# A change to a kernel

A Trainium2 kernel in raw Bass. Each change is traced through the code before it is run; then its result is given, and at the end why.

## The inputs

From the reference program:

~~~python
D_MODEL = 1024
BATCH = 1
SEQ = 512
DEPTH = 1
N_META = 16
CHUNK = 128
PAD_FRONT = CHUNK - N_META
D_MIX = D_MODEL
RET_HEADS = 4
RET_DK = D_MIX // 2 // RET_HEADS
RET_DV = D_MIX // 2 // RET_HEADS
MLSTM_HEADS = 4
MLSTM_DH = D_MIX // 2 // MLSTM_HEADS
CONV_K = 5
N_EXPERTS = 16
EC_CAPACITY = 2
D_FF = 128 * ((8 * D_MODEL // 3 + 127) // 128)
ROPE_BASE = 10000.0
EPS = 1e-6
NEG = -1e30
RET_QK = RET_HEADS * RET_DK
RET_V = RET_HEADS * RET_DV
ML_W = MLSTM_HEADS * MLSTM_DH
N_GATES = 4 * MLSTM_HEADS
PROJ_SIZES = (RET_QK, RET_QK, RET_V, RET_V, ML_W, ML_W, ML_W, ML_W, N_GATES)
PROJ_COLS = sum(PROJ_SIZES)
SPLIT_AT = tuple(int(s) for s in np.cumsum(PROJ_SIZES)[:-1])
N_MEM = 256
SSD_D_INNER = D_MODEL
SSD_HEAD_DIM = 64
SSD_HEADS = SSD_D_INNER // SSD_HEAD_DIM
SSD_GROUPS = 4
SSD_HEADS_PER_GROUP = SSD_HEADS // SSD_GROUPS
SSD_STATE = 128
SSD_CONV = 4
SSD_CHUNK = 128
SSD_CONV_DIM = SSD_D_INNER + 2 * SSD_GROUPS * SSD_STATE
DIL_HEADS_PER_GROUP = 4
def setup_inputs(seed=0):
    out = dict(first_inputs(seed))
    for name, value in second_inputs(seed + 1).items():
        if name != "x":
            out[name + "_2"] = value
    return out
def setup_inputs(seed=0):
    import zlib
    import numpy as np
    out = dict(_drawn_inputs(seed))
    spreads = {}
    factors = {'conv_b': 3.337,
     'dil_q_norm_w_2': 6.268,
     'dil_k_norm_w_2': 6.015,
     'mem_norm_w_2': 5.351,
     'mem_q_norm_w_2': 7.268,
     'mem_k_norm_w_2': 5.875,
     'ssd_conv_b_2': 8.0,
     'ssd_d_2': 8.0,
     'ssd_norm_w_2': 5.457,
     'norm_ffn_w_2': 3.942}
    for name, (base, spread) in spreads.items():
        noise = np.random.default_rng([zlib.crc32(name.encode()), seed]).standard_normal(out[name].shape)
        drawn = base * np.exp(spread * noise) if base else spread * noise
        out[name] = jnp.asarray(drawn.astype(out[name].dtype))
    for name, factor in factors.items():
        out[name] = (out[name] * factor).astype(out[name].dtype)
    return out
~~~

## The kernel

This version passes the check below. Parts that the changes do not touch are left out, as marked.

~~~python
from contextlib import ExitStack, contextmanager
import concourse.bass as bass
from concourse import mybir
ALU = mybir.AluOpType
ACT = mybir.ActivationFunctionType
F32 = mybir.dt.float32
I32 = mybir.dt.int32
U32 = mybir.dt.uint32
F32R = mybir.dt.float32r
AX_X = mybir.AxisListType.X
P = 128
D = 1024
KD = D // P
SEQ = 512
META = 16
TOK = SEQ + META
# ... lines 17 to 19 left out
NT = SEQ // P
# ... lines 21 to 24 left out
HEADS = 4
# ... lines 26 to 39 left out
class Stage:
    def __init__(self, nc, name):
        self.nc, self.name, self.stack = nc, name, ExitStack()
# ... lines 43 to 47 left out
    def sb(self, name, shape, dt=F32, side="left"):
        return self.stack.enter_context(self.nc.sbuf_tensor(f"{self.name}_{name}", shape, dt, side=side))
    def ps(self, name, shape, dt=F32):
        return self.stack.enter_context(self.nc.psum_tensor(f"{self.name}_{name}", shape, dt))
    def sem(self, name):
        return self.nc.alloc_semaphore(f"{self.name}_{name}")
@contextmanager
def own_semaphores(nc):
    before = nc.snapshot_sems()
# ... lines 57 to 59 left out
class InOrder:
    def __init__(self, eng, sem):
        self.eng, self.sem, self.n = eng, sem, 0
# ... lines 63 to 79 left out
def normalise(nc, name, x, tiles, gain_col, ident, xT, gain_row=None, kept=None, feed=None, prime=False, loads=(), ahead=None):
# ... lines 81 to 200 left out
class Job:
    def __init__(self, kind, offset, width, emit, eng, col=0, rows=P, parts=1, tokens=SEQ, after=None,
                 store=None, follow=()):
        self.kind, self.offset, self.width, self.emit, self.eng = kind, offset, width, emit, eng
        self.col, self.rows, self.parts, self.tokens, self.after = col, rows, parts, tokens, after
        self.store, self.follow = store, follow
def token_jobs(tiles, width, emit, eng="act"):
# ... lines 208 to 220 left out
def project(nc, name, chunks, wide=256, k_max=KD):
# ... lines 222 to 224 left out
    place = []
# ... lines 226 to 229 left out
    with Stage(nc, name) as st:
        raw = st.sb("raw", [P, 2, k_max, wide])
# ... lines 232 to 234 left out
        raw_in = [st.sem("raw_in0"), st.sem("raw_in1")]
        high_done, low_done, product_done = st.sem("high_done"), st.sem("low_done"), st.sem("product_done")
# ... lines 237 to 306 left out
class Feed:
    def __init__(self, nc, st, name, chunks, banks=3, wide=256, k_max=KD, pause=(), lead=0):
        self.nc, self.chunks, self.banks = nc, chunks, banks
        self.jobs = [(c, job) for c, (_, _, js, *_) in enumerate(chunks) for job in js]
        self.first, self.last = {}, {}
        for n, (c, _) in enumerate(self.jobs):
            self.first.setdefault(c, n)
            self.last[c] = n
        counts = {"act": 0, "dve": 0}
        self.place, self.stores = [], {}
        for n, (_, job) in enumerate(self.jobs):
            counts[job.eng] += 1
            self.place.append((job.eng, counts[job.eng]))
            if job.store is not None:
                self.stores[n] = len(self.stores)
        self.sides = [c for c, chunk in enumerate(chunks) if len(chunk) > 3]
        self.lag = banks - 1
        self.lead, self.loaded = lead, set()
        self.when = [n + lead + banks * sum(1 for p in pause if p <= n) for n in range(len(self.jobs))]
        self.job_at = {t: n for n, t in enumerate(self.when)}
        self.n_chunks, self.ticks = len(chunks), self.when[-1] + banks + 3
        self.begin = self.end = 0
        self.at = {"pe": 0, "act": 0, "dve": 0, "pool": 0, "sp": 0}
        self.raw = st.sb(name + "_raw", [P, 2, k_max, wide])
        self.high = st.sb(name + "_high", [P, 2, k_max, wide], F32R)
        self.low = st.sb(name + "_low", [P, 2, k_max, wide], F32R)
        self.staging = st.sb(name + "_staging", [P, 4, max(wide, HALF)]) if self.stores else None
        self.side = st.sb(name + "_side", [P, 2, NT, wide]) if self.sides else None
        self.side_in = [st.sem(f"{name}_side_in{r}") for r in range(2)] if self.sides else []
        self.out = st.ps(name + "_out", [P, banks, 512])
        self.raw_in = [st.sem(f"{name}_raw_in{r}") for r in range(2)]
        self.high_done, self.low_done, self.product_done = (
            st.sem(f"{name}_{s}") for s in ("high_done", "low_done", "product_done"))
        self.taken = {"act": st.sem(name + "_taken_by_act"), "dve": st.sem(name + "_taken_by_dve")}
        self.stored = [st.sem(f"{name}_stored{r}") for r in range(4)] if self.stores else []
# ... lines 342 to 348 left out
    def share(self, engine, r, rounds):
        stop = self.begin + (self.end - self.begin) * (r + 1) // rounds
        now = range(self.at[engine], stop)
        self.at[engine] = max(self.at[engine], stop)
# ... lines 353 to 367 left out
        rows, width = (job.rows, job.width) if job.kind == "token" else (job.width, job.tokens)
        return self.staging[:rows, self.stores[n] % 4, 0:width]
    def first_loads(self, sp):
        for c in range(2):
            sp.dma_start(self.slot_of(self.raw, c), self.chunks[c][0]).then_inc(self.raw_in[c], 16)
            self.loaded.add(c)
    def sp(self, sp, r=0, rounds=1):
# ... lines 375 to 434 left out
        elif c in self.sides:
# ... lines 436 to 441 left out
    def follow(self, engine, which, t):
        for late in range(3):
# ... lines 444 to 474 left out
    def run(self, ticks=None, extra=None, last=None, first=None):
        self.allot(self.ticks if ticks is None else ticks)
        with self.nc.Block() as block:
            @block.sync
            def _(sp):
                if extra is not None:
                    extra(sp)
                self.sp(sp)
                if last is not None:
                    last(sp)
            @block.scalar
            def _(act):
                self.act(act)
            @block.vector
            def _(dve):
                if first is not None:
                    first(dve)
                self.dve(dve)
            @block.gpsimd
            def _(pool):
                self.pool(pool)
            @block.tensor
            def _(pe):
                self.pe(pe)
    def load(self, name, pairs, ticks, before=None):
# ... lines 500 to 508 left out
def split_of(st, name, shape, side="left"):
    return st.sb(name + "_high", shape, F32R, side=side), st.sb(name + "_low", shape, F32R, side=side)
def split_buffers(nc, name, pairs):
    with Stage(nc, name) as st:
        high_done, low_done = st.sem("high_done"), st.sem("low_done")
# ... lines 514 to 527 left out
    for c, i, rows, part in parts:
        order.issue(dve.bn_stats(stats[:rows, c, :], y[:rows, i, part]))
    order.settle()
    for c, i, rows, part in parts:
# ... lines 532 to 536 left out
    for c, i, rows, part in parts:
# ... lines 538 to 691 left out
def mlstm_gates(nc, io, cols, gates16, gates, ident, g_col, exp_col, scratch, feed):
    with Stage(nc, "mlg") as st:
# ... lines 694 to 696 left out
        run = st.sb("run", [HEADS, 2, TOK])
# ... lines 698 to 778 left out
def mlstm(nc, io, qk, v1, mo, y, g_col, exp_col, max_dram, feed, mo_last):
# ... lines 780 to 784 left out
    ring = 4
    W = P + 1
    with Stage(nc, "mls") as st:
        raw = st.sb("raw", [P, n_t, TOK])
# ... lines 789 to 806 left out
        def place(n):
            if n == 0:
                return mixed[:META, 1, W:2 * W]
            return mixed[:, (n - 1) // 3, (n - 1) % 3 * W:((n - 1) % 3 + 1) * W]
        with nc.Block() as block:
# ... lines 812 to 940 left out
            def _(pe):
                def score(h):
# ... lines 943 to 969 left out
def turn_rows(nc, name, x, tiles, ident, xT, k_tiles=KD, feed=None):
# ... lines 971 to 1018 left out
def route(nc, io, h, h_dram, u, u_dram, uT, w, ident, slot_gate, slot_tok, ring):
    n_t = len(ALL_TILES)
    with Stage(nc, "route") as st:
# ... lines 1022 to 1034 left out
        with nc.Block() as block:
# ... lines 1036 to 1046 left out
            def _(pe):
# ... lines 1048 to 1053 left out
                for i, rows, col in ALL_TILES:
                    at = 512 if i == NT else i * P
# ... lines 1056 to 1104 left out
FF_BLOCKS = [b for c in range(FF_N) for b in [("gate", c), ("up", c)] + ([("down", c - 2)] if c >= 2 else [])]
# ... lines 1106 to 1108 left out
class ExpertRing:
    def __init__(self, io, st):
        self.tensors = {
            "gate": io["w_gate"][0].rearrange("e (k p) f -> e p k f", p=P),
            "up": io["w_up"][0].rearrange("e (k p) f -> e p k f", p=P),
            "down": io["w_down"][0].rearrange("e (t p) d -> e p t d", p=P),
        }
        self.raw = st.sb("expert_raw", [P, FF_RING, KD * FF_CHUNK])
        self.high = st.sb("expert_high", [P, FF_RING, KD * FF_CHUNK], F32R)
        self.raw_in = [st.sem(f"expert_raw_in{s}") for s in range(FF_RING)]
        self.high_done = st.sem("expert_high_done")
    def shape_of(self, q):
        kind, c = FF_BLOCKS[q]
# ... lines 1122 to 1130 left out
    def load(self, sp, e, q):
        kind, c = FF_BLOCKS[q]
# ... lines 1133 to 1139 left out
    def first_loads(self, sp):
        for q in range(FF_RING):
            self.load(sp, 0, q)
def expert_ffn(nc, io, u_dram, slot_gate, slot_tok, ident, h_dram, ring):
    assert FF_NB % FF_RING == 0 and FF_N % 2 == 0
    per_slot = FF_NB // FF_RING
    at = {b: q for q, b in enumerate(FF_BLOCKS)}
    block_of, half_of, raw, high, raw_in, high_done = (
        ring.block_of, ring.half_of, ring.raw, ring.high, ring.raw_in, ring.high_done)
    with Stage(nc, "ffn") as st:
# ... lines 1150 to 1164 left out
        low_done, block_used = (st.sem(s) for s in ("low_done", "block_used"))
# ... lines 1166 to 1193 left out
        with nc.Block() as block:
# ... lines 1195 to 1229 left out
            def _(pe):
# ... lines 1231 to 1243 left out
                with pe.Fori(0, EXPERTS) as e:
# ... lines 1245 to 1264 left out
                    def down(c):
# ... lines 1266 to 1300 left out
            def _(act):
# ... lines 1302 to 1307 left out
                def expert(e, first=False):
                    for q in range(FF_NB):
                        if q >= FF_RING or not first:
                            act.wait_ge(block_used, e * FF_NB + q + 1)
                            act.wait_ge(raw_in[q % FF_RING], (e * per_slot + q // FF_RING) * 16 + 16)
                            for h in range(2):
                                act.copy(half_of(high, q, h), half_of(raw, q, h)).then_inc(high_done, 1)
                        if q == FF_RING - 1 and not first:
                            take_result(e - 1)
                        for step, c in follow_ups(q):
# ... lines 1318 to 1325 left out
                            else:
                                n = width // P * CAP
                                act.wait_ge(turn_done, e * FF_N + c + 3)
                                if c >= 2:
                                    act.wait_ge(block_used, used(e, "down", c - 2))
                                act.copy(t_high[:, s, 0:n], turn_p[:, turn_slot(c), 0:n]).then_inc(t_high_done, 1)
                def take_x(e, a):
                    act.wait_ge(x_turned, 2 * e + a + 3)
                    act.copy(x_part(x_high, a), x_turned_part()).then_inc(x_high_done, 1)
# ... lines 1335 to 1341 left out
            def _(dve):
                dve.sem_inc(hidden_done, 2)
                dve.sem_inc(t_low_done, 2)
                dve.sem_inc(low_done, 2 * FF_RING)
                def take_result(e):
                    dve.wait_ge(block_used, used(e, "down", FF_N - 1))
# ... lines 1348 to 1350 left out
                def expert(e, first=False):
                    for q in range(FF_NB):
                        for h in range(2):
                            dve.wait_ge(high_done, (e * FF_NB + q) * 2 + h + 1)
                            dve.tensor_tensor(half_of(low, q, h), half_of(raw, q, h),
                                              half_of(high, q, h).bitcast(F32), ALU.subtract).then_inc(low_done, 1)
# ... lines 1357 to 1384 left out
def first_block(nc, io, h, h_dram, ident, dbg=None):
# ... lines 1386 to 1390 left out
    with Stage(nc, "b1") as st:
# ... lines 1392 to 1398 left out
        with Stage(nc, "mix") as mx:
            uT = split_of(mx, "uT", [P, KD, TOK], side="right")
            rv = mx.sb("rv", [P, NT + 1, MIX])
            late = {}
# ... lines 1403 to 1449 left out
            def added(k0, source):
                chunks = []
                for n in range(D // 256):
                    cols_n = slice(n * 256, (n + 1) * 256)
                    def emit(nc, i, r, ps, cols_n=cols_n):
# ... lines 1455 to 1484 left out
            with Stage(nc, "ml") as s2:
# ... lines 1486 to 1490 left out
                with Stage(nc, "mlin") as s3:
                    late["gates16"] = s3.sb("gates16", [N_GATES, TOK])
                    gates = s3.sb("gates", [HEADS, 4, TOK])
                    with Stage(nc, "conv") as s4:
                        late["padded"] = s4.sb("padded", [P, 2, TOK + CONV_K - 1])
                        late["acc"] = s4.sb("acc", [P, 2, TOK])
                        def clear_pads(dve):
                            dve.memset(late["padded"][:, :, 0:2], 0.0).then_inc(pads, 1)
                            dve.memset(late["padded"][:, :, TOK + 2:TOK + 4], 0.0).then_inc(pads, 1)
# ... lines 1500 to 1522 left out
        with Stage(nc, "moe") as s1:
            ring = ExpertRing(io, s1)
# ... lines 1525 to 1539 left out
SSD_RATIO = SSD_HEADS // SSD_GROUPS
# ... lines 1541 to 1558 left out
PEER_HEADS = 8
PEER_KEYS = 128
PEER_TOP = 16
PEER_SLOTS = PEER_HEADS * PEER_TOP
# ... lines 1563 to 1568 left out
def rms_groups(nc, name, xs, groups, width, gain, feed=None):
# ... lines 1570 to 1704 left out
def ssd(nc, io, xbc, acum_dram, acum_col, x_dt, z, y, feed, z_end):
    ring = 2 * SSD_RATIO
    with Stage(nc, "ssd") as st:
        raw = st.sb("raw", [P, NT, SEQ])
# ... lines 1709 to 1718 left out
        with nc.Block() as block:
# ... lines 1720 to 1740 left out
            def _(act):
                for p in range(SSD_HEADS):
                    g = p // SSD_RATIO
                    if p % SSD_RATIO == 0:
                        if p:
                            act.wait_ge(weight_ready, NT * p)
                        for n in range(NT):
                            act.wait_ge(scored, g * NT + n + 1)
                            act.copy(raw[:, n, n * P:], scores[:, (g * NT + n) % 2, n * P:]).then_inc(raw_ready, 1)
# ... lines 1750 to 1802 left out
            def _(pe):
                def score(g):
# ... lines 1805 to 1890 left out
def attend(nc, name, units, ident, groups, wide, scale, s, pT, feed):
    n_u = len(units)
    rounds = n_u + 2
    with Stage(nc, name) as st:
# ... lines 1895 to 1902 left out
        with nc.Block() as block:
            @block.tensor
            def _(pe):
                def score(u):
# ... lines 1907 to 1943 left out
            def _(dve):
                order = InOrder(dve, dve_order)
                for u in range(rounds):
                    if u < n_u:
# ... lines 1948 to 1951 left out
                        now = s[u % 2][:, :, 0:w]
# ... lines 1953 to 1968 left out
            def _(act):
                for u in range(rounds):
                    if 1 <= u <= n_u:
# ... lines 1972 to 1974 left out
                        for g in range(groups):
                            m = v * groups + g
                            act.wait_ge(turn_done, m + 1)
                            act.copy(pT[v % 2][:, g, 0:w], turned[:, m % 2, 0:w]).then_inc(turn_out, 1)
                    if u < n_u:
# ... lines 1980 to 1983 left out
                        now = s[u % 2][:, :, 0:w]
# ... lines 1985 to 1993 left out
def best16(dve, order, rows, n):
    for vals, where, x in rows:
        if n:
            dve.wait_ge(order.sem, order.n - len(rows) + 1)
        if n == 0:
            order.issue(dve.max(vals[:, 0:8], x))
        elif n == 1:
            order.issue(dve.max_index(where[:, 0:8], vals[:, 0:8], x))
        elif n == 2:
            order.issue(dve.match_replace(x, vals[:, 0:8], x, -3.0e38))
        elif n == 3:
            order.issue(dve.max(vals[:, 8:16], x))
        else:
# ... lines 2007 to 2021 stand in the diff
            def emit(nc, ps):
                if c >= ring:
                    nc.scalar.wait_ge(scored, c - ring + 1)
                return nc.scalar.copy(qT[:, c % ring, :], ps)
            def score(nc):
                if c >= 2:
                    nc.tensor.wait_ge(sc_taken, c - 1)
                for i in range(NT):
                    last = nc.tensor.matmul(ps_scores[:, c % 2, i * P:(i + 1) * P], qT[:, c % ring, i * P:(i + 1) * P],
                                            keys[:, c, :], start=True, stop=True)
# ... lines 2032 to 2045 stand in the diff
        feed.allot(1)
# ... lines 2047 to 2053 stand in the diff
PEER_BLOCKS = 2 * PAIRS
PR_RAW = 3
G_TOK = 4
G_GROUPS = DTOK // G_TOK
G_BATCH = 16
G_BATCHES = DTOK // G_BATCH
# ... lines 2060 to 2065 stand in the diff
def peer_tables(inputs):
    import numpy as np
    down = np.asarray(inputs["peer_down_2"])[0].reshape(PEER_KEYS, PAIRS, 2, KD, P)
    up = np.asarray(inputs["peer_up_2"])[0].reshape(PEER_KEYS, PEER_KEYS, D)
    return {"peer_down_t": np.ascontiguousarray(down.transpose(1, 4, 2, 3, 0)),
            "peer_up_t": np.ascontiguousarray(up.swapaxes(0, 1))}
SEL_TILES = [DENSE] + list(range(DENSE))
def peer_plan():
    plan = [[] for _ in range(PEER_BLOCKS)]
    last = SEL_PIECES - 1
    sel = [(i, n) for i in range(NT) for n in range(SEL_PIECES)]
    finish = list(range(NT))
    groups = [(i, n) for i in range(DENSE) for n in range(P // G_TOK)]
    rows = [("dot", n) for n in range(PEER_SLOTS)] + [("coef", 0)] + [("acc", n) for n in range(PEER_SLOTS)]
    before = {"dot": ("finish", 0), "coef": ("dot", PEER_SLOTS - 1), "acc": ("coef", 0)}
    at = {}
    def place(b, task):
        plan[b].append(task)
        at[task] = b
    def placed_by(b, task):
        return task in at and at[task] <= b
# ... lines 2087 to 2093 stand in the diff
        while sel and budget > 0:
            i, n = sel[0]
            if i >= 2 and n >= 6 and not placed_by(b - 1, ("finish", i - 1)):
                break
            place(b, ("sel", *sel.pop(0)))
            budget -= SEL_COST[n]
            if group_ready(b) and many < most_groups:
                place(b, ("g", *groups.pop(0)))
                many += 1
        while group_ready(b) and many < most_groups:
            place(b, ("g", *groups.pop(0)))
            many += 1
        taken = 0
        most = 1 if sel else 3 if b < PAIRS else 2 + (b % 3 == 0)
        while rows and taken < most:
            kind, n = rows[0]
            if not placed_by(b if kind == "acc" else b - 2, before[kind]):
                break
            place(b, rows.pop(0))
            taken += 1
# ... lines 2114 to 2124 stand in the diff
        self.part = st.sb("part", [P, 2, H, T], U32)
        self.partf = st.sb("partf", [P, 2, H, T])
        self.picked = st.sb("picked", [P, 2, H, T])
        self.shift = st.sb("shift", [P, H, T])
        self.iota = st.sb("iota", [P, PEER_KEYS])
        self.total = st.sb("total", [P, H])
        self.gates = st.sb("gates", [P, 2, PEER_SLOTS])
        self.row_gates = st.sb("row_gates", [P, PEER_SLOTS])
        self.row_f = st.sb("row_f", [P, 2, PEER_SLOTS])
        self.iota_in = st.sem("iota_in")
# ... lines 2135 to 2140 stand in the diff
        if n == 0:
            v, ix = self.v[:, SEL_TILES[i], :, :], self.ix[:, SEL_TILES[i], :, :]
            order(dve.tensor_copy(self.ixf[:, :, :], ix))
            v4 = v.rearrange("p (h c) t -> p h c t", c=2)
            order(dve.tensor_tensor(cand[:, :, :, :], v4[:, :, 0, :].unsqueeze(3).broadcast_to([P, H, T, T]),
                                    v4[:, :, 1, :].unsqueeze(2).broadcast_to([P, H, T, T]), ALU.add))
        elif n < 6:
            best16(dve, order, [(top[:, i % 2, h, :], self.pos[:, h, :],
# ... lines 2149 to 2157 left out
        elif n < 13:
# ... lines 2159 to 2161 left out
            match = self.match[:, :].rearrange("p (h t a) -> p h t a", h=H, t=T)
# ... lines 2163 to 2182 left out
    def finish(self, i, turned):
        H, T, order, dve = PEER_HEADS, PEER_TOP, self.order, self.dve
        dve.wait_ge(self.exp_ready, i + 1)
        gates = self.row_gates[:, :] if i == 0 else self.gates[:, i % 2, :]
# ... lines 2187 to 2189 left out
        order(dve.tensor_reduce(self.total[:, :], t, AX_X, ALU.add))
        order(dve.reciprocal(self.total[:, :], self.total[:, :]))
# ... lines 2192 to 2221 stand in the diff
        staged = spread[:, 4 * D:8 * D].rearrange("p (s k t) -> p s k t", s=2, t=G_BATCH)
        g_tile = spread[:, 0:6 * D].rearrange("p (s n k t) -> p s n k t", s=2, n=G_BATCHES, k=G_KEYS)
        a_tile = spread[:, 6 * D:6 * D + 4 * DTOK].rearrange("p (s j t) -> p s j t", s=2, j=2)
        pairs_of = hn_high[:, :, :].rearrange("p k t -> p (k t)")
        c_high = pairs_of[:, 0:4 * DTOK].rearrange("p (s j t) -> p s j t", s=2, j=2)
        c_low = hn_low[:, :, :].rearrange("p k t -> p (k t)")[:, 0:4 * DTOK].rearrange(
# ... lines 2228 to 2234 stand in the diff
        turn_done, turn_taken, onehot_done, group_done, group_taken = (
            st.sem(x) for x in ("turn_done", "turn_taken", "onehot_done", "group_done", "group_taken"))
# ... lines 2237 to 2243 left out
        row_in = [st.sem(f"row_in{s}") for s in range(ROW_RING)]
        def groups_taken(engine, count):
            engine.wait_ge(group_taken, min(count, by_act))
            if count > by_act:
                engine.wait_ge(group_taken_dve, count - by_act)
# ... lines 2249 to 2251 left out
        def low_half(engine, q, half):
            cols = slice(half * D, (half + 1) * D)
# ... lines 2254 to 2262 stand in the diff
            else:
                engine.wait_ge(summed, q - PAIRS + 1)
# ... lines 2265 to 2283 stand in the diff
                                         io["peer_up_t"][2 * b:2 * b + 2].rearrange("j p d -> p j d")
                                         ).then_inc(raw_in[q % PR_RAW], 16)
                    b = q - 5
                    if 0 <= b < PAIRS:
                        sp.wait_ge(gelu_done, 2 * b + 2)
                        sp.dma_start(a_dram[b], gelu[:, b % 2, :, :].rearrange("p j t -> p (j t)")
# ... lines 2290 to 2317 left out
                sp.dma_start(h[:, 0:DENSE, :], h_dram.rearrange("t p d -> p t d")).then_inc(h_back, 16)
                sp.dma_start(out[DENSE * P:NT * P, :], h[:, DENSE, :]).then_inc(stored, 16)
# ... lines 2320 to 2324 left out
            def _(pool):
                def gather(n):
                    table, which = (io["peer_down_2"][0], 0) if n < PEER_SLOTS else (
                        io["peer_up_t"].rearrange("k p d -> (k p) d"), 1)
                    slot = n % PEER_SLOTS
                    if n == 0:
                        pool.wait_ge(select.selected, 1)
                        pool.tensor_copy(row_idx[:, :, :], select.row_f[:, :, :]).then_inc(idx_done, 1)
                        pool.wait_ge(idx_done, 1)
                    if n >= ROW_RING:
                        pool.wait_ge(row_used, n - ROW_RING + 1)
                    elif n == DENSE + 1:
                        pool.wait_ge(h_out, 16)
                    pool.indirect_dma_start(
                        rows[n % ROW_RING], None, table,
                        bass.IndirectOffsetOnAxis(ap=row_idx[:, which, slot:slot + 1], axis=0)
# ... lines 2341 to 2348 stand in the diff
                        pool.wait_ge(a_in[b % 2], 16 * (b // 2 + 1))
                        pool.wait_ge(g_in[g % 2], 16 * (g // 2 + 1))
# ... lines 2351 to 2361 left out
            def _(pe):
                def turn(i):
                    pe.wait_ge(select.finished, i + 2)
# ... lines 2365 to 2379 left out
                for q in range(PAIRS):
                    tasks = [t for t in plan[q] if t[0] == "g" or (t[0] == "finish" and t[1] >= 1)]
                    d_high, d_low = (buf[:, q % 2, :].rearrange("p (j k c) -> p j k c", j=2, k=KD)
                                     for buf in (high, low))
# ... lines 2384 to 2390 stand in the diff
                            last = split_matmul(pe, ps[:, tile % 4, 0:DTOK], d_high[:, j, k, :], d_low[:, j, k, :],
                                                hn_high[:, k, 0:DTOK], hn_low[:, k, 0:DTOK],
# ... lines 2393 to 2395 left out
                            if k % 2 and tasks and not (j == 0 and k == 1):
                                kind, i, *n = tasks.pop(0)
# ... lines 2398 to 2402 left out
                pe.wait_ge(gelu_done, 2 * PAIRS)
# ... lines 2404 to 2425 left out
            def _(act):
                act.wait_ge(select.iota_in, 16)
                for q in range(PEER_BLOCKS + 2):
                    if q < PEER_BLOCKS:
                        if q >= 2:
                            used(act, q - 2)
                        act.wait_ge(raw_in[q % PR_RAW], 16 * (q // PR_RAW + 1))
                        for half in range(2):
                            cols = slice(half * D, (half + 1) * D)
                            act.copy(high[:, q % 2, cols], raw[:, q % PR_RAW, cols]).then_inc(high_done, 1)
# ... lines 2436 to 2444 left out
                    for task in (plan[q - 1] if 1 <= q <= PEER_BLOCKS else ()):
# ... lines 2446 to 2460 left out
                        elif task[0] == "sel" and task[2] == last_piece:
                            i = task[1]
                            act.wait_ge(select.top_ready, i + 1)
                            act.activation(select.top[:, i % 2, :, :], select.top[:, i % 2, :, :], ACT.Exp
                                           ).then_inc(select.exp_ready, 1)
                        elif task == ("dot", PEER_SLOTS - 1):
                            act.wait_ge(row_used, PEER_SLOTS)
                            act.activation(dots[:, :], dots[:, :], ACT.Gelu).then_inc(dots_gelu, 1)
# ... lines 2469 to 2486 left out
                    b = q - PAIRS
                    if 0 <= b < PAIRS:
                        act.wait_ge(product_done, b + 1)
                        if b == 0:
                            act.wait_ge(scored, 2 * PAIRS)
                        act.copy(c_high[:, b % 2, :, :], a_tile[:, b % 2, :, :]).then_inc(c_high_done, 1)
            @block.vector
# ... lines 2494 to 2500 stand in the diff
                        dve.wait_ge(c_high_done, b + 1)
                        dve.tensor_tensor(c_low[:, b % 2, :, :], a_tile[:, b % 2, :, :],
                                          c_high[:, b % 2, :, :].bitcast(F32), ALU.subtract).then_inc(c_low_done, 1)
                    for task in (plan[q - 1] if 1 <= q <= PAIRS else ()):
                        if task[0] == "g" and group_no[task] >= by_act:
                            n = group_no[task]
# ... lines 2507 to 2509 left out
                                dve.wait_ge(staged_out[batch % 2], 16 * (batch // 2))
                            dve.tensor_copy(staged_part(n), ps[:, 4 + n % 2, :].rearrange("p (t k) -> p k t", t=G_TOK)
# ... lines 2512 to 2518 stand in the diff
                        elif kind == "g":
                            i, n = task[1], group_no[task]
# ... lines 2521 to 2523 left out
                            first = turned[:, i, 0, task[2] * G_TOK:(task[2] + 1) * G_TOK]
                            dve.tensor_tensor(onehot[:, n % AB_RING, 0, :, :],
                                              select.iota[:, :].unsqueeze(1).broadcast_to([P, G_TOK, PEER_KEYS]),
                                              first.unsqueeze(2).broadcast_to([P, G_TOK, PEER_KEYS]),
                                              ALU.is_equal).then_inc(onehot_done, 1)
                        elif kind == "dot":
                            n = task[1]
                            row = rows[n % ROW_RING]
                            dve.wait_ge(row_in[n % ROW_RING], 16 * (n // ROW_RING + 1))
                            dve.scalar_tensor_tensor(row, row, 1.0, hn[:, DENSE, :], ALU.mult, ALU.mult,
# ... lines 2534 to 2547 stand in the diff
                    dve.wait_ge(tile_summed, t + 1)
                    dve.tensor_tensor(h[:, t, :].rearrange("p (a b) -> p a b", a=2),
                                      h[:, t, :].rearrange("p (a b) -> p a b", a=2),
                                      ps[:, 2 * t:2 * t + 2, :], ALU.add).then_inc(added, 1)
def final_norms(nc, io, h_dram, x, others, ident, uT, feed):
    with Stage(nc, "fin") as st:
# ... lines 2554 to 2564 left out
        turn_done, high_done, low_done = (st.sem(s) for s in ("turn_done", "high_done", "low_done"))
# ... lines 2566 to 2569 left out
        with nc.Block() as block:
            @block.sync
            def _(sp):
                sp.dma_start(x[:, 0, :], h_dram[META:META + P, :]).then_inc(x_in[0], 16)
                sp.dma_start(gains[:, 0, :], io["final_g_row"].partition_broadcast(P)).then_inc(gains_in, 16)
                sp.dma_start(gains[:, 1, :], io["mix_g_row_2"].partition_broadcast(P)).then_inc(gains_in, 16)
                for i in range(1, NT):
                    sp.dma_start(x[:, i, :], h_dram[META + i * P:META + (i + 1) * P, :]).then_inc(x_in[i], 16)
# ... lines 2578 to 2582 left out
            def _(act):
                act.wait_ge(cleared, 1)
                for s in range(NT + 2):
# ... lines 2586 to 2596 left out
                    if s >= 2:
                        act.wait_ge(turn_done, s - 1)
                        act.copy(part(uT[0], s - 2), turned_of(s - 2)).then_inc(high_done, 1)
# ... lines 2600 to 2602 left out
            def _(dve):
# ... lines 2604 to 2606 left out
                for s in range(NT + 2):
# ... lines 2608 to 2619 left out
                    if s >= 2:
                        dve.wait_ge(high_done, s - 1)
                        dve.tensor_tensor(part(uT[1], s - 2), turned_of(s - 2), part(uT[0], s - 2).bitcast(F32),
                                          ALU.subtract).then_inc(low_done, 1)
# ... lines 2624 to 2628 left out
            def _(pe):
                for i in range(NT):
                    pe.wait_ge(scale_done[1], i + 1)
                    if i >= 2:
                        pe.wait_ge(low_done, i - 1)
# ... lines 2634 to 2638 left out
def second_block(nc, io, x, h_dram, ident, out, dbg=None):
    w_in = io["w_in_2"][0].rearrange("(k p) c -> p k c", p=P)
    a_dram = nc.dram_tensor("scratch_a", [PAIRS, P, 2 * DTOK], F32).ap()
    g_dram = nc.dram_tensor("scratch_g", [G_LOADS, P, G_BATCHES, G_KEYS * G_BATCH], F32).ap()
    hd_dram = nc.dram_tensor("scratch_hd", [DENSE, P, D], F32).ap()
# ... lines 2644 to 2647 left out
    with Stage(nc, "b2") as st:
# ... lines 2649 to 2652 left out
        with Stage(nc, "branches") as br:
# ... lines 2654 to 2658 left out
            with own_semaphores(nc), Stage(nc, "ssdbuf") as s1:
# ... lines 2660 to 2665 left out
                conv_done, silu_done, x_stored = s1.sem("conv_done"), s1.sem("silu_done"), s1.sem("x_stored")
                w0, b0 = COLS_2["conv_w"][0], COLS_2["conv_b"][0]
                def convolved(t):
                    def emit(nc, ps):
# ... lines 2670 to 2699 left out
                    Job("channel", 0, SSD_HEADS, lambda nc, ps: nc.vector.tensor_copy(dt_raw[:, :], ps), "dve")]))
# ... lines 2701 to 2726 left out
            with own_semaphores(nc), Stage(nc, "dilbuf") as s1:
# ... lines 2728 to 2778 left out
            with own_semaphores(nc), Stage(nc, "merge") as s1:
# ... lines 2780 to 2786 left out
                gated = s1.sem("gated")
                n_gated = [0]
                x_back = s1.sem("x_back")
# ... lines 2790 to 2806 left out
                def added(n, i, rows, col):
                    cols = slice(n * 256, (n + 1) * 256)
                    def emit(nc, ps):
# ... lines 2810 to 2871 left out
                feed.run()
                out_side.stack.close()
        if dbg: dbg("hmix2", x[:, 0:NT, :])
        with Stage(nc, "peerbuf") as s1:
            hn = s1.sb("hn", [P, NT, D])
# ... lines 2877 to 2884 stand in the diff
        ident = st.sb("ident", [P, P])
        h_dram = nc.dram_tensor("scratch_h", [TOK, D], F32).ap()
        with own_semaphores(nc):
            first_block(nc, io, h, h_dram, ident)
        second_block(nc, io, h, h_dram, ident, out)
def constants():
    import numpy as np
    f = np.float32
    half = P // 2
# ... lines 2894 to 2951 left out
    arrays, io = {}, {}
    for name, a in {**constants(), **layouts({k: np.asarray(v) for k, v in inputs.items()})}.items():
        arrays[f"in_{name}"] = np.ascontiguousarray(a)
        io[name] = nc.dram_tensor(f"in_{name}", a.shape, mybir.dt.from_np(a.dtype), kind="ExternalInput").ap()
# ... lines 2956 to 2959 left out
~~~

## The check

Each version is built for the chip and then run in the instruction-level simulator with its race detector on. The run must end, and the outputs must be finite and agree with the reference within bounds. A version can fail by a data race, a semaphore race, a deadlock, NaN or inf, wrong values, a read of memory that it has not written, or a refusal by the build. The simulator fills memory that was never written with NaN and refuses most reads of bytes that still belong to an earlier tile.

## Change 1, to the kernel above

~~~diff
--- before.py
+++ after.py
@@ -2007,15 +2007,16 @@
             order.issue(dve.max_index(where[:, 8:16], vals[:, 8:16], x))
     if n == 4:
         order.settle()
-def query_scores(nc, io, x, hn, hnT, ident, v, ix):
+def query_scores(nc, io, x, hn, hnT, ident, v, ix, late, table):
     hc = 2 * PEER_HEADS
-    ring = 4
+    ring = 3
+    now = hc - LATE
     w_q = io["peer_w_query_2"][0].rearrange("(k p) c -> p k c", p=P)
     with Stage(nc, "query") as st:
         gain_row = st.sb("gain_row", [P, D])
         keys = st.sb("keys", [P, hc, PEER_KEYS])
         qT = st.sb("qT", [P, ring, SEQ])
-        sc = st.sb("sc", [P, NT, hc, PEER_KEYS])
+        sc = st.sb("sc", [P, NT, now, PEER_KEYS])
         scored, sc_taken = (st.sem(s) for s in ("scored", "sc_taken"))
         dve_order = InOrder(nc.vector, st.sem("best_order"))
         def job(c):
@@ -2032,14 +2033,15 @@
                 last.then_inc(scored, 1)
             def take(nc):
                 nc.scalar.wait_ge(scored, c + 1)
-                nc.scalar.copy(sc[:, :, c, :], ps_scores[:, c % 2, :].rearrange("p (i k) -> p i k", i=NT)
-                               ).then_inc(sc_taken, 1)
+                nc.scalar.copy(sc[:, :, c, :] if c < now else late[:, :, c - now, :],
+                               ps_scores[:, c % 2, :].rearrange("p (i k) -> p i k", i=NT)).then_inc(sc_taken, 1)
             def best(nc):
                 nc.vector.wait_ge(sc_taken, c + 1)
                 rows = [(v[:, i, c, :], ix[:, i, c, :], sc[:, i, c, :]) for i in range(NT)]
                 for n in range(5):
                     best16(nc.vector, dve_order, rows, n)
-            return Job("channel", c % 2 * P, P, emit, "act", follow=[("pe", score), ("act", take), ("dve", best)])
+            return Job("channel", c % 2 * P, P, emit, "act",
+                       follow=[("pe", score), ("act", take)] + ([("dve", best)] if c < now else []))
         feed = Feed(nc, st, "proj_query", [(w_q[:, :, n * 256:(n + 1) * 256], hnT, [job(2 * n), job(2 * n + 1)])
                                            for n in range(PEER_HEADS)], banks=2, lead=1)
         ps_scores = st.ps("ps_scores", [P, 2, 512])
@@ -2047,7 +2049,7 @@
         normalise(nc, "norm4", x, SEQ_TILES, None, ident, hnT, gain_row=gain_row, kept=hn, feed=feed, prime=True,
                   loads=[(gain_row[:, :], io["ffn_g_row_2"].partition_broadcast(P)),
                          (keys[:, :, :], io["sub_keys"])])
-        feed.run()
+        feed.run(last=table.first_loads)
 DENSE = NT - 1
 DTOK = DENSE * P
 PAIRS = PEER_KEYS // 2
@@ -2060,6 +2062,7 @@
 G_KEYS = 8
 G_LOADS = PEER_KEYS // G_KEYS
 AB_RING = 4
+LATE = 2
 ROW_RING = 7
 SEL_COST = [2.7] + [3.3, 3.9, 3.9, 3.3, 3.9] + [1.0] + [2.3] * 6 + [0.9]
 SEL_PIECES = len(SEL_COST)
@@ -2087,7 +2090,10 @@
     def group_ready(b):
         return groups and placed_by(b - 2, ("finish", groups[0][0] + 1))
     for b in range(PEER_BLOCKS):
-        budget, many = 6.0, 0
+        budget, many = 6.0 if at.get(("finish", 0), b) < b - 1 else 7.2, 0
+        if b < LATE:
+            place(b, ("late", b))
+            budget -= 6.4
         most_groups = 2 if sel else 3 - b % 2
         if finish and placed_by(b - 2, ("sel", finish[0], last)):
             place(b, ("finish", finish.pop(0)))
@@ -2114,11 +2120,22 @@
     assert not sel and not finish and not groups and not rows
     assert max(b for t, b in at.items() if t[0] == "g") + 6 < PAIRS
     return plan, at
+class TableRing:
+    def __init__(self, io, st):
+        self.down = io["peer_down_t"]
+        self.raw = st.sb("table_raw", [P, PR_RAW, 2 * D])
+        self.raw_in = [st.sem(f"table_raw_in{s}") for s in range(PR_RAW)]
+    def load_down(self, sp, q):
+        sp.dma_start(self.raw[:, q % PR_RAW, :], self.down[q].rearrange("p j k c -> p (j k c)")
+                     ).then_inc(self.raw_in[q % PR_RAW], 16)
+    def first_loads(self, sp):
+        for q in range(PR_RAW):
+            self.load_down(sp, q)
 class Selection:
-    def __init__(self, nc, io, st, found, match, cand):
+    def __init__(self, nc, io, st, found, late, match, cand):
         self.dve = nc.vector
         hc, H, T = 2 * PEER_HEADS, PEER_HEADS, PEER_TOP
-        (self.v, self.ix), self.match, self.cand = found, match, cand
+        (self.v, self.ix), self.late, self.match, self.cand = found, late, match, cand
         self.ixf = st.sb("ixf", [P, hc, T])
         self.top = st.sb("top", [P, 2, H, T])
         self.pos = st.sb("pos", [P, H, T], U32)
@@ -2135,6 +2152,11 @@
         self.selected, self.top_ready, self.exp_ready, self.finished = (
             st.sem(x) for x in ("selected", "top_ready", "exp_ready", "finished"))
         self.order = InOrder(self.dve, st.sem("sel_order"))
+    def late_rows(self, c):
+        at = 2 * PEER_HEADS - LATE + c
+        rows = [(self.v[:, i, at, :], self.ix[:, i, at, :], self.late[:, i, c, :]) for i in range(NT)]
+        for n in range(5):
+            best16(self.dve, self.order, rows, n)
     def piece(self, i, n, turned):
         H, T, order, dve = PEER_HEADS, PEER_TOP, self.order, self.dve
         part, partf, picked, top, cand = self.part, self.partf, self.picked, self.top, self.cand
@@ -2192,30 +2214,30 @@
         order(dve.tensor_tensor(gates.rearrange("p (h t) -> p h t", h=H), t,
                                 self.total[:, :].unsqueeze(2).broadcast_to([P, H, T]), ALU.mult))
         dve.sem_inc(self.finished, 1)
-def peer_experts(nc, io, hn, hnT, h, ident, found, a_dram, g_dram, h_dram, out):
+def peer_experts(nc, io, hn, hnT, h, ident, found, late, table, a_dram, g_dram, h_dram, out):
     plan, at = peer_plan()
     group_no = {t: i * (P // G_TOK) + n for i in range(DENSE) for n in range(P // G_TOK) for t in [("g", i, n)]}
     group_at = [at[t] for t in sorted(group_no, key=group_no.get)]
     row_at = [at[("dot", n)] for n in range(PEER_SLOTS)] + [at[("acc", n)] for n in range(PEER_SLOTS)]
     last_piece = SEL_PIECES - 1
     n_rows = 2 * PEER_SLOTS
+    early = at[("dot", 0)] - 2
     rows_chosen = at[("sel", 0, last_piece)]
     per_batch = G_BATCH // G_TOK
     selected_by = at[("sel", NT - 1, last_piece)]
     by_act = per_batch * -(-sum(1 for b in group_at if b <= selected_by + 1) // per_batch)
     with Stage(nc, "peer") as st:
-        raw = st.sb("raw", [P, PR_RAW, 2 * D])
+        raw, raw_in = table.raw, table.raw_in
         high = st.sb("high", [P, 2, 2 * D], F32R)
         low = st.sb("low", [P, 2, 2 * D], F32R)
         match = st.sb("match", [P, PEER_SLOTS * PEER_TOP])
         cand = st.sb("cand", [P, PEER_HEADS, PEER_TOP, PEER_TOP])
-        select = Selection(nc, io, st, found, match, cand)
+        select = Selection(nc, io, st, found, late, match, cand)
         turned = st.sb("turned", [P, DENSE, 4, P])
         spread = st.sb("spread", [P, 8 * D])
         gelu = st.sb("gelu", [P, 2, 2, DTOK])
         row_idx = st.sb("row_idx", [P, 2, PEER_SLOTS], U32)
         dots = st.sb("dots", [P, PEER_SLOTS])
-        coef = st.sb("coef", [P, PEER_SLOTS])
         ps = st.ps("ps", [P, 8, 512])
         hn_high, hn_low = hnT
         onehot = spread[:, 0:4 * D].rearrange("p (s w t c) -> p s w t c", s=AB_RING, w=2, t=G_TOK)
@@ -2228,7 +2250,6 @@
             "p (s j t) -> p s j t", s=2, j=2)
         rows = [hn[:, i, :] for i in range(DENSE)] + [h[:, NT, :]] + [h[:, i, :] for i in range(DENSE)]
         assert len(rows) == ROW_RING
-        raw_in = [st.sem(f"raw_in{s}") for s in range(PR_RAW)]
         low_done_pool = st.sem("low_done_pool")
         high_done, low_done, scored, summed, gelu_done = (
             st.sem(x) for x in ("high_done", "low_done", "scored", "summed", "gelu_done"))
@@ -2254,9 +2275,17 @@
             engine.wait_ge(high_done, 2 * q + half + 1)
             return engine.tensor_tensor(low[:, q % 2, cols], raw[:, q % PR_RAW, cols],
                                         high[:, q % 2, cols].bitcast(F32), ALU.subtract)
+        def low_made(engine, q, half):
+            if half == 0 and q < PAIRS and q >= early:
+                engine.wait_ge(low_done, q - early + 1)
+            elif q < PAIRS:
+                engine.wait_ge(low_done_pool, 2 * q + half + 1 if q < early else early + q + 1)
+            else:
+                engine.wait_ge(low_done, PAIRS - early + 2 * (q - PAIRS) + half + 1)
         def lows_made(engine, q):
-            engine.wait_ge(low_done, q + 1 if q < PAIRS else PAIRS + 2 * (q - PAIRS + 1))
-            engine.wait_ge(low_done_pool, min(q + 1, PAIRS))
+            if q < PAIRS:
+                low_made(engine, q, 0)
+            low_made(engine, q, 1)
         def used(engine, q):
             if q < PAIRS:
                 engine.wait_ge(scored, 2 * (q + 1))
@@ -2265,19 +2294,13 @@
         with nc.Block() as block:
             @block.sync
             def _(sp):
-                def load_down(q):
-                    sp.dma_start(raw[:, q % PR_RAW, :], io["peer_down_t"][q].rearrange("p j k c -> p (j k c)")
-                                 ).then_inc(raw_in[q % PR_RAW], 16)
-                load_down(0)
                 sp.dma_start(select.iota[:, :], io["c_iota128"].partition_broadcast(P)).then_inc(select.iota_in, 16)
-                load_down(1)
                 sp.dma_start(h_dram.rearrange("t p d -> p t d"), h[:, 0:DENSE, :]).then_inc(h_out, 16)
                 for q in range(PEER_BLOCKS + 6):
-                    if 2 <= q < PEER_BLOCKS:
-                        if q >= PR_RAW:
-                            lows_made(sp, q - PR_RAW)
+                    if PR_RAW <= q < PEER_BLOCKS:
+                        lows_made(sp, q - PR_RAW)
                         if q < PAIRS:
-                            load_down(q)
+                            table.load_down(sp, q)
                         else:
                             b = q - PAIRS
                             sp.dma_start(raw[:, q % PR_RAW, :].rearrange("p (j d) -> p j d", j=2),
@@ -2341,8 +2364,8 @@
                     ).then_inc(row_in[n % ROW_RING], 16)
                 done = 0
                 for q in range(PEER_BLOCKS):
-                    if q < PAIRS:
-                        low_half(pool, q, 1).then_inc(low_done_pool, 1)
+                    for half in (0, 1) if q < early else (1,) if q < PAIRS else ():
+                        low_half(pool, q, half).then_inc(low_done_pool, 1)
                     b = q - PAIRS + 1
                     if 0 <= b < PAIRS:
                         g = 2 * b // G_KEYS
@@ -2384,7 +2407,7 @@
                     for j in range(2):
                         tile = 2 * q + j
                         pe.wait_ge(high_done, tile + 1)
-                        pe.wait_ge(low_done if j == 0 else low_done_pool, q + 1)
+                        low_made(pe, q, j)
                         if tile >= 4:
                             pe.wait_ge(gelu_done, tile - 3)
                         for k in range(KD):
@@ -2494,7 +2517,7 @@
             def _(dve):
                 accumulated = 0
                 for q in range(PEER_BLOCKS):
-                    for half in range(1 if q < PAIRS else 2):
+                    for half in () if q < early else (0,) if q < PAIRS else (0, 1):
                         low_half(dve, q, half).then_inc(low_done, 1)
                     b = q - PAIRS
                     if 0 <= b < PAIRS:
@@ -2512,7 +2535,9 @@
                                             ).then_inc(group_taken_dve, 1)
                     for task in plan[q]:
                         kind = task[0]
-                        if kind == "sel":
+                        if kind == "late":
+                            select.late_rows(task[1])
+                        elif kind == "sel":
                             select.piece(task[1], task[2], turn_taken)
                         elif kind == "finish":
                             select.finish(task[1], turn_taken)
@@ -2534,14 +2559,14 @@
                                                      accum_out=dots[:, n:n + 1]).then_inc(row_used, 1)
                         elif kind == "coef":
                             dve.wait_ge(dots_gelu, 1)
-                            dve.tensor_tensor(coef[:, :], dots[:, :], select.row_gates[:, :], ALU.mult
+                            dve.tensor_tensor(dots[:, :], dots[:, :], select.row_gates[:, :], ALU.mult
                                               ).then_inc(coef_done, 1)
                             dve.wait_ge(coef_done, 1)
                         elif kind == "acc":
                             n = PEER_SLOTS + task[1]
                             dve.wait_ge(row_in[n % ROW_RING], 16 * (n // ROW_RING + 1))
                             dve.wait_ge(row_used, n)
-                            dve.scalar_tensor_tensor(h[:, DENSE, :], rows[n % ROW_RING], coef[:, task[1]:task[1] + 1],
+                            dve.scalar_tensor_tensor(h[:, DENSE, :], rows[n % ROW_RING], dots[:, task[1]:task[1] + 1],
                                                      h[:, DENSE, :], ALU.mult, ALU.add).then_inc(row_used, 1)
                 dve.wait_ge(h_back, 16)
                 for t in range(DENSE):
@@ -2877,8 +2902,10 @@
             hnT = split_of(s1, "hnT", [P, KD, SEQ])
             found = (s1.sb("found", [P, NT, 2 * PEER_HEADS, PEER_TOP]),
                      s1.sb("found_at", [P, NT, 2 * PEER_HEADS, PEER_TOP], U32))
-            query_scores(nc, io, x, hn, hnT, ident, *found)
-            peer_experts(nc, io, hn, hnT, x, ident, found, a_dram, g_dram, hd_dram, out)
+            late = s1.sb("late", [P, NT, LATE, PEER_KEYS])
+            table = TableRing(io, s1)
+            query_scores(nc, io, x, hn, hnT, ident, *found, late, table)
+            peer_experts(nc, io, hn, hnT, x, ident, found, late, table, a_dram, g_dram, hd_dram, out)
 def two_blocks(nc, io, out):
     with Stage(nc, "top") as st:
         h = st.sb("h", [P, NT + 1, D])
~~~

### Trace

1. Hunks in order.
   - query_scores: `ring` 4→3, `sc` holds 14 of 16 columns, and two score columns go to `late`. `best` is dropped for c = 14 and 15.
   - `feed.run(last=table.first_loads)` moves three table loads ahead.
   - `LATE = 2`.
   - peer_plan: new budget rule and tasks `("late", b)` for b = 0, 1.
   - TableRing: owns `table_raw` and `table_raw_in`.
   - Selection gains `late_rows`.
   - peer_experts: `early`, `raw` and `raw_in` from the table, `coef` dropped.
   - `low_made`/`lows_made` rewritten. The SP loop starts at q = 3. Pool takes both low halves for q < early, and DVE skips them.
   - coef is written into `dots`.
   - second_block allocates `late` and `table`.

2. Is ring 3 safe for qT? `emit` waits `scored >= c - ring + 1`. For c = 3 that is 1, so score 0 is complete before slot 0 is overwritten. For c = 15 it is 13, so score 12 (slot 0) is complete. On PE, the wait inside `score` for c-3 asks `sc_taken` only up to take c-5. No printed wait makes it depend on emit c. The overwrite is ordered.

3. Who writes `late`? ACT's take: for c = 14, `late[:, :, 0, :]`; for c = 15, `late[:, :, 1, :]`. Shapes are [P, 4, 128] on both sides, with a PSUM read and an SBUF write, which is legal on ScalarE. The reader is DVE in the next Block. The shorter follow list is of a kind Feed already takes (default `follow=()`). This closes.

4. Table loads. `first_loads` issues q = 0, 1, 2 onto slots 0, 1, 2, with 16 on each `raw_in`. ACT waits 16, 16, 16. At q = 3 SP calls `lows_made(sp, 0)` and loads slot 0, and ACT waits 32. The DMA may still be in flight when the query Block ends, but its semaphore and bytes belong to s1, and the consumers wait for the full 16, which the Trainium skill's DMA page gives as the sign that all data landed. This closes.

5. Low-half counts. Pool for q < early: the increment for (q, half) is number 2q+half+1, matching `low_made`. For q >= early only half 1: 2·early + (q-early+1) = early+q+1, matching. DVE: half 0 of q = early is number 1, and of q = 63 is 64-early. For q = 64, halves 0 and 1 are 65-early and 66-early, and the formula gives PAIRS-early+0+1 and +2. `lows_made` asks both halves for q < 64 and half 1 beyond. All trips agree, with no missing increment.

6. dots as coefficient. `tensor_tensor(dots, dots, row_gates)` is elementwise in place, after `dots_gelu`, and DVE then waits `coef_done`. Its readers are the later acc tasks. No later dot task writes it, since rows places all dots before coef. Clean.

7. SBUF bytes in the peer stage. Outer: h 20480, ident 512, hn 16384, hnT 32768, found 8192, late 4096, table 24576 = 107008.
   Inner: high and low 32768, match and cand 16384, ixf and top 2048, pos 512, part, partf and picked 3072, shift and iota 1024, total 32, gates 1024, row_gates 512, row_f 1024, turned 6144, spread 32768, gelu 6144, row_idx 1024, dots 512 = 104992.
   The sum is 212000 against about 212992 (208 KiB usable per the Trainium skill's SBUF page). About 800 bytes remain for b2's own tensors, whose lines are left out. The printed tensors fit; a refusal is possible but not shown.

8. Query stage: 107008 + gain_row 4096 + keys 8192 + qT 6144 + sc 28672 + feed 49152 = 203264, leaving about 9,600 for normalise's scratch, whose lines are left out. No refusal is shown.

9. The plan by hand, b = 0. `at.get(("finish", 0), 0)` returns 0, and 0 < -1 is false, so budget is 7.2. `place(0, ("late", 0))`, then budget is 7.2 - 6.4 = 0.8. No finish is ready. `while sel and budget > 0`: sel[0] is (0, 0); the guard `i >= 2 and n >= 6` is false; `("sel", 0, 0)` is placed in block 0. Budget becomes -1.9. plan[0] = [late 0, sel (0,0)].
   b = 1: budget is 7.2 - 6.4 = 0.8 again, giving plan[1] = [late 1, sel (0,1)].
   b = 2: budget 7.2, sel (0,2) and (0,3).
   b = 3: (0,4), (0,5) and possibly (0,6).
   Nothing in the loop makes the first sel piece depend on both late tasks.

10. Does sel (0,0) need late 1? DVE at q = 0 runs `late_rows(0)`: at = 16 - 2 + 0 = 14, writing v and ix column 14 for all four tiles. Next comes `select.piece(0, 0, ...)`: SEL_TILES[0] = DENSE = 3, `v = self.v[:, 3, :, :]`, `ix = self.ix[:, 3, :, :]`, all 16 columns. `tensor_copy(self.ixf, ix)` reads column 15. The candidate add reads `v4[:, :, 1, :]`, whose h = 7 is column 2·7+1 = 15.

11. Could column 15 have been written elsewhere? In the query stage `best` is attached only `if c < now`, that is c = 0..13. `late_rows(1)` writes at = 15, but it stands in plan[1], issued on DVE after all of plan[0]. `found` and `found_at` are allocated fresh in peerbuf and passed only to these two functions; the printed lines contain no memset of them. So `ix[:, 3, 15, :]` and `v[:, 3, 15, :]` have no writer before the first read. DVE program order fixes this on every schedule, and `order.settle()` covers only column 14.

12. Later tiles: sel (1, 0) comes after block 1, so all of its columns exist. Only tile 3's first piece is hit. With that block placement, sel (0,13) lands about block 5, finish 0 at 7, dot 0 at 9, early = 7, so `early` is sensible and no cycle appears.

13. Ranking. The read of found column 15 before its write is certain and occurs in the first peer block, ahead of any output. The bytes are either unwritten or left from an earlier stage's tile, so the memory check should object at `tensor_copy(self.ixf, ix)`, before any NaN reaches an output. The space margin is a lesser, unproven risk. The forecast is a read of memory never written under that tile.

Verdict before the run: it reads memory that it has not written, or goes out of bounds (chance of passing: 4 in 100).

### Result

The version read memory that it had not written, or went out of bounds.

~~~text
RuntimeError: Attempt to read data for sbuf tensor peerbuf_found_at (id: 192) accessed memory that's potentially conflicting with
  - merge_proj_br_raw (line 49, 
~~~

## Trying a fix

Steps 9 to 11 found it. The read of `peerbuf_found_at` is likely `tensor_copy(self.ixf, ix)` in block 0: column 15 there still belongs to `merge_proj_br_raw`, since `late_rows(1)` stands in block 1. `peer_plan` must hold the first piece back. The message is cut.

~~~diff
--- before.py
+++ after.py
@@ -2100,4 +2100,6 @@
         while sel and budget > 0:
             i, n = sel[0]
+            if not placed_by(b, ("late", LATE - 1)):
+                break
             if i >= 2 and n >= 6 and not placed_by(b - 1, ("finish", i - 1)):
                 break
~~~

Block 0 keeps only late 0; block 1 holds late 1 and then piece (0,0), so both columns of `v` and `ix` are written first. In floating point, 7.2 - 3.3 - 3.9 stays just above zero, so block 2 takes pieces 1 to 3. From block 3 the plan equals the failing one, so `early` stays 7 and the assertions hold. A second fault behind the first, in left-out lines, is the remaining risk. Chance of passing: 87 in 100.

The patched version passed the check.

The run confirms that waiting for the last late task removes the refused read; no chip ran the patched version. It cures the order and adds none beyond need: piece (0,0) may still share block 1 with late 1, behind it. It moves piece (0,0) from block 0 to block 1 and piece (0,1) from block 1 to block 2. Placing both late tasks ahead of the first piece in block 0 would be another cure, which no run tested.

## Why change 1 failed

The rule is that bytes may be read only after the write that the reader needs from them, and that the simulator refuses most reads of bytes still belonging to an earlier tile. Its first half comes from the code's data flow, its second from the stated check. Before the change, `best` filled all 16 columns in the query stage, a Block ahead of any selection piece. A chip would be harmed too (not run): the copy and the candidate add would take stale bytes for tile 3's last head.

The trace in hindsight. The trace's forecast was right. Steps 9 to 11 decided it, and they hold. Recounted: 107008 + 104992 = 212000, leaving about 800 bytes; 203264 in the query stage, leaving about 9,600; low-half increments 65-early and 66-early at q = 64; dot 0 at block 9, so early = 7. The space doubts of steps 7 and 8 rested on left-out tensors. The patched version keeps the same allocations and passed, so they fit. It also keeps the ring of 3, the moved loads, the low-half counts and `dots` as coefficient, which agrees with those steps closing, though no run tested any of them alone.

To carry over. When work that fills columns of a buffer is deferred into a task plan, list which task writes each column and confirm that the first task reading all columns is placed after the last writer, running the budget loop for the first blocks.
